# A change to a kernel

A Trainium2 kernel in raw Bass. Each change is traced through the code before it is run; then its result is given, and at the end why.

## The inputs

From the reference program:

~~~python
D_MODEL = 1024
BATCH = 1
SEQ = 512
DEPTH = 2
N_POOL_LAYERS = DEPTH // 2
N_ATTN_LAYERS = DEPTH - N_POOL_LAYERS
POOL_WINDOWS = (2, 4, 8, 16)
N_POOL_GROUPS = len(POOL_WINDOWS)
POOL_GROUP_DIM = D_MODEL // N_POOL_GROUPS
BRANCHES = ((128, 1), (512, 4), (2048, 16))
N_BRANCHES = len(BRANCHES)
HEAD_DIM = 64
N_HEADS = D_MODEL // HEAD_DIM
D_ATTN = N_HEADS * HEAD_DIM
ATTN_BLOCK = 128
D_FF = 2816
CONV_WIDTH = 3
EPS = 1e-6
ADA_SCALE = 0.5
CHUNK = 64
HEAD_DIM_2 = 128
MIX_WIDTH = D_MODEL
RET_WIDTH = MIX_WIDTH // 2
SB_WIDTH = MIX_WIDTH - RET_WIDTH
N_RET_HEADS = RET_WIDTH // HEAD_DIM_2
N_SB_HEADS = SB_WIDTH // HEAD_DIM_2
D_FF_2 = ((8 * D_MODEL // 3 + 255) // 256) * 256
SB_BLOCK = 128
ROPE_BASE = 10000.0
IN_WIDTHS = (RET_WIDTH, RET_WIDTH, RET_WIDTH, RET_WIDTH, SB_WIDTH, SB_WIDTH, SB_WIDTH)
IN_WIDTH = sum(IN_WIDTHS)
IN_SPLITS = tuple(int(c) for c in np.cumsum(IN_WIDTHS)[:-1])
_drawn_inputs = setup_inputs
def setup_inputs(seed=0):
    out = dict(first_inputs(seed))
    for name, value in second_inputs(seed + 1).items():
        if name != "x":
            out[name + "_2"] = value
    return out
def setup_inputs(seed=0):
    import zlib
    import numpy as np
    out = dict(_drawn_inputs(seed))
    spreads = {}
    factors = {'kv_norm_g': 4.282,
     'kv_ada_b': 5.988,
     'ffn_conv_b': 6.619,
     'ret_norm_g_2': 5.876,
     'sb_norm_g_2': 3.352,
     'norm2_g_2': 3.292,
     'final_g_2': 2.865}
    for name, (base, spread) in spreads.items():
        noise = np.random.default_rng([zlib.crc32(name.encode()), seed]).standard_normal(out[name].shape)
        drawn = base * np.exp(spread * noise) if base else spread * noise
        out[name] = __import__('jax').numpy.asarray(drawn.astype(out[name].dtype))
    for name, factor in factors.items():
        out[name] = (out[name] * factor).astype(out[name].dtype)
    return out
~~~

## The kernel

This version passes the check below. Parts that the changes do not touch are left out, as marked.

~~~python
import math
import numpy as np
import concourse.bass as bass
from concourse import mybir
F32 = mybir.dt.float32
F32R = mybir.dt.float32r
ALU = mybir.AluOpType
ACT = mybir.ActivationFunctionType
AX_X = mybir.AxisListType.X
D, S, F, KC, FC, HC = 1024, 512, 2816, 8, 22, 11
NEG = -1.0e30
EPS = 1e-6
# ... lines 13 to 18 left out
def plan():
# ... lines 20 to 42 left out
    shift, scale = ada("ada_w", 0, 0, list(range(8))), ada("ada_w", 0, 8, list(range(8, 16)))
# ... lines 44 to 52 left out
    first = ffn(("ffn_w_up", 0), ("ffn_w_up", FC), "ffn_w_down", 0)
# ... lines 54 to 127 left out
POOL0, FFN0, ATT0, WO0, FFN1, IN0, OUT0, FFN2, IN1, OUT1, FFN3 = (0, 17, 77, 149, 157, 217, 245, 253, 313, 341, 349)
# ... lines 129 to 132 left out
RES = {"pool": 0, FFN0: 11, WO0: 30, FFN1: 41, OUT0: 57, FFN2: 65, OUT1: 81, FFN3: 89}
# ... lines 134 to 151 left out
def mm_at(t):
    if t in POOL_IN:
        return 5 + POOL_IN.index(t)
    return t + 1 if t < 4 else 15 if t in POOL_GRP else t + 7
def banks():
    every, n, of = (0, 1, 2, 3, 4, 5, 6), 0, {}
    def take(key, among=every):
        nonlocal n
        n += 1
        of[key] = among[n % len(among)]
# ... lines 162 to 169 left out
        for key, n in zip(keys, among):
# ... lines 171 to 176 left out
    for t in range(FFN0 + 3, ATT0 - 3):
        take(t)
    place(halves(ATT0 - 3, 2, "norm2") + list(range(ATT0, ATT0 + 3)), (5, 6, 0, 1, 5, 6, 7, 2, 3, 4))
    for t in range(ATT0 + 3, WO0):
        take(t, (0, 1))
    for t in range(WO0, WO0 + 3):
        take(t, (0, 1, 4))
    for t in range(WO0 + 3, FFN1 - 3):
        take(t, (2, 3, 5, 6, 7))
    place(halves(FFN1 - 3, 3, "norm3") + list(range(FFN1, FFN1 + 3)), (0, 1, 2, 3, 4, 5, 7, 6, 0, 1))
    for t in range(FFN1 + 3, IN0):
        take(t)
# ... lines 189 to 197 stand in the diff
    return of
def blocks(m):
    return (1 if m == 0 else 2), (1 if m < 2 else 2)
# ... lines 201 to 207 left out
def turn_banks():
    order = []
# ... lines 210 to 222 left out
BANK = banks()
# ... lines 224 to 227 left out
        self.engine, self.met = engine, {}
    def wait_ge(self, sem, value):
        if value > self.met.get(id(sem), 0):
            self.engine.wait_ge(sem, value)
            self.met[id(sem)] = value
class Core:
    def __init__(self, nc, stream, cd, colsd, xt, basd, attd, retd, out):
# ... lines 235 to 241 left out
        self.H1H, self.H1L = at("H1H", 18432, 4096, F32R), at("H1L", 35072, 4096, F32R)
# ... lines 243 to 248 left out
        self.PS = [nc.alloc_psum_tensor(f"PS{i}", [128, 512], F32) for i in range(8)]
# ... lines 250 to 287 left out
        self.HH, self.HL = at("H2Hc", 115456, 4096, F32R), at("H2Lc", 132096, 4096, F32R)
        self.RT = at("RT", 148480, 3072)
        self.Q = [at(f"Q{i}", 160768 + 2048 * i, 512) for i in range(3)]
        self.K = [at(f"K{i}", 166912 + 2048 * i, 512) for i in range(3)]
        self.G = [at(f"G{i}", 173056 + 2048 * i, 512) for i in range(2)]
        self.W = [at("WS", 177152, 2048), at("WR", 219136, 2048)]
        self.CT, self.MU = at("CT", 227328, 4), at("MU", 227392, 16)
        self.TMP = {"k": at("TMP0", 185344, 512), "q": at("TMP1", 187392, 512)}
        self.AA, self.SPL = at("AA", 189440, 1280), at("SPL", 194560, 1280)
        self.SPH, self.SPO = at("SPH", 199680, 1280, F32R), at("SPO", 204800, 1280, F32R)
        self.KR = at("KR", 209920, 256, F32R)
        self.OB = [at(f"OB{i}", 210944 + 2048 * i, 512) for i in range(2)]
        self.OC = [at(f"OC{i}", 215040 + 2048 * i, 512) for i in range(2)]
        self.ONES = self.ONE128[:, :]
        self.IDENT, self.STRICT, self.MEANS = self.BAS[:, 0:128], self.BAS[:, 384:512], self.BAS[:, 512:576]
        self.ONE, self.EPSC = self.KON[:, 0:1], self.KON[:, 1:2]
# ... lines 304 to 313 left out
        self.hi, self.lod, self.mm = sem("hi"), sem("lod"), sem("mm")
# ... lines 315 to 318 left out
        self.res, self.xh, self.xl = sem("res"), sem("xh"), sem("xl")
# ... lines 320 to 325 left out
        self.qk, self.vf, self.vt, self.vv, self.s1, self.b4, self.ex, self.nd = (
            sem(n) for n in ("qk", "vf", "vt", "vv", "s1", "b4", "ex", "nd"))
# ... lines 328 to 330 left out
        self.kr, self.turn, self.tmp1, self.tmp2, self.rot, self.sinp, self.rq = (
            sem(n) for n in ("kr", "turn", "tmp1", "tmp2", "rot", "sinp", "rq"))
        self.sexp, self.mx, self.sqk, self.g0 = (sem(n) for n in ("sexp", "mx", "sqk", "g0"))
        self.vw, self.turned, self.ct, self.ws, self.wr = (sem(n) for n in ("vw", "turned", "ct", "ws", "wr"))
        self.zr, self.rd, self.ro, self.oo_r, self.rsq, self.gs = (
            sem(n) for n in ("zr", "rd", "ro", "oo_r", "rsq", "gs"))
        self.zs, self.abs, self.lnp, self.spl, self.zf, self.msk, self.sph, self.spo = (
            sem(n) for n in ("zs", "abs", "lnp", "spl", "zf", "msk", "sph", "spo"))
        self.lat, self.laf, self.wex, self.wst, self.so, self.oo_s, self.ssq = (
            sem(n) for n in ("lat", "laf", "wex", "wst", "so", "oo_s", "ssq"))
        self.fmm, self.fln, self.frs, self.fy, self.fg, self.fh, self.fl = (
            sem(n) for n in ("fmm", "fln", "frs", "fy", "fg", "fh", "fl"))
# ... lines 343 to 347 left out
    def mod(self, first, n=8):
# ... lines 349 to 368 left out
def chunk(buf, k):
    return buf[:, 512 * k:512 * k + 512]
# ... lines 371 to 376 left out
def residue(ap, r, n):
    return ap[:, 0:128 * n].rearrange("p (m r j) -> p m r j", r=4, j=32)[:, :, r, :]
def apart(ap, m, g):
# ... lines 380 to 388 stand in the diff
    return buf[:, :].rearrange("p (h y d) -> p y h d", h=4, y=4)[:, y]
def pe_program(c):
    nc, q = c.nc, Queue(c.nc.tensor)
    PS = c.PS
    free = {}
    def vacate(b):
        if b in free:
            q.wait_ge(*free[b])
    def mm(out, weights, moving, start, stop):
        return nc.tensor.matmul(out, weights, moving, start=start, stop=stop, skip_group_check=True)
# ... lines 399 to 403 left out
    def gemm(t, H, L, ready, freed, mid=None, order=None):
        b, n = BANK[t], UNITS[TILES[t][0]][2][TILES[t][1]][3]
        order = order or tuple(range(n))
# ... lines 407 to 415 left out
        free[b] = freed
# ... lines 417 to 425 left out
        free[b] = freed
    def group(t0, inputs, freed, order=tuple(range(8)), split=4, hook=None):
        for n, k in enumerate(order[:split]):
            for x in range(3):
                H, L, ready = inputs[x]
                if n == 0:
                    q.wait_ge(*c.low(t0 + x))
                    vacate(BANK[t0 + x])
                q.wait_ge(*ready(k))
                three(PS[BANK[t0 + x]][:, :], t0 + x, 128 * k, chunk(H, k), chunk(L, k), n == 0, False)
                if hook:
                    hook(3 * n + x)
        for x in range(3):
            H, L, ready = inputs[x]
            for k in order[split:]:
                q.wait_ge(*ready(k))
                ins = three(PS[BANK[t0 + x]][:, :], t0 + x, 128 * k, chunk(H, k), chunk(L, k), False, k == order[-1])
            ins.then_inc(c.mm, 1)
            free[BANK[t0 + x]] = freed[x]
# ... lines 445 to 448 left out
    def norm(v, b):
# ... lines 450 to 454 left out
        mm(PS[b][:, :], c.ONES, c.squared(v, 7)[:, :], False, True).then_inc(c.nmm, 1)
        free[b] = (c.nln, NORMN[v] + 1)
    def half_norm(v, b, part):
# ... lines 458 to 461 left out
        mm(PS[b][:, 0:256], c.ONES, part_of(c.squared(v, 7), 0, part), False, True).then_inc(c.nmm, 1)
        free[b] = (c.nln, NORMN[v] + 1 + part)
    def halves(t, H, L, v, bank, first, order=None):
        n = UNITS[TILES[t][0]][2][TILES[t][1]][3]
        order = order or tuple(range(n))
# ... lines 467 to 479 left out
    def entry(t0, H, L, ready, v, bank, freed):
        def some(x, part, k):
# ... lines 482 to 507 left out
    def split(first):
# ... lines 509 to 517 left out
        ins = mm(PS[b][:, :], c.ONES, chunk(c.PM, k), k == 0, k == 7)
    ins.then_inc(c.nmm, 1)
    free[b] = (c.nln, 1)
# ... lines 521 to 536 left out
        free[x] = (c.pu, x + 1)
# ... lines 538 to 552 left out
    for n in range(5):
        gemm(9 + n, c.H1H, c.H1L, lambda k: (c.gol, late_first.index(k) + 1), (c.res, RES["pool"] + n + 1),
             order=late_first)
# ... lines 556 to 591 left out
        free[b] = (c.vv, 3 * p + x + 1)
    def scores(p, m):
        i, u = p % 2, 4 * p + m
        QT, KT = c.QT[i], c.KT[i]
        n, w = blocks(m)
        q.wait_ge(c.qk, 6 * p + 6)
        for hh in range(2):
            po, b = slice(64 * hh, 64 * hh + 64), 2 + hh
            vacate(b)
            mm(PS[b][:, 0:128 * n], QT[po, 128 * m:128 * m + 128], KT[po, 128 * (m + 1 - n):128 * m + 128], True, True)
        for g in (1, 2):
            for r in range(4):
                for hh in range(2):
                    po, o = slice(64 * hh, 64 * hh + 64), 512 * g + 128 * m + 32 * r
                    out = apart(PS[2 + hh][32 * r:32 * r + 32, :], m, g)
                    keys = residue(KT[po, 512 * g:512 * g + 512], r, 2 * w)
                    ins = mm(out, QT[po, o:o + 32], keys, False, True)
                    if g == 2 and r == 3:
                        ins.then_inc(c.s1, 1)
                        free[2 + hh] = (c.b4, 2 * u + hh + 1)
    def turn_p(p, m):
        u = 4 * p + m
        n, w = blocks(m)
        tiles = [c.SB[u % 2][:, 512 * hh + 128 * x:512 * hh + 128 * x + 128] for x in range(n, n + w) for hh in range(2)]
        tiles += [c.SB[u % 2][:, 512 * hh + 128 * x:512 * hh + 128 * x + 128] for hh in range(2) for x in range(n)]
        q.wait_ge(c.nd, 2 * u + 2)
        for x in range(sets(m)):
            b = TURN["p", u, x]
            vacate(b)
            turn4(b, tiles[4 * x:4 * x + 4], c.tr)
            free[b] = (c.ptd, turned(u + 1)[1]) if x else (c.pta, u + 1)
    def values(p, i):
        u, VV = 4 * p + 2 * i, c.VV[p % 2]
        both = c.PT[:, :].rearrange("p (i n) -> p i n", i=2)
        w = blocks(2 * i)[1]
        q.wait_ge(c.pta, u + 2)
        q.wait_ge(c.ptd, turned(u + 2)[1])
        q.wait_ge(c.vv, 3 * p + 1 + w)
        vacate(5)
        for j in range(2):
            m = 2 * i + j
            n = blocks(m)[0]
            for x in range(n):
                for hh in range(2):
                    o, t = 128 * (m + 1 - n + x) + 64 * hh, 1024 * j + direct(m, hh, x)
                    mm(PS[5][64 * hh:64 * hh + 64, 128 * j:128 * j + 128], VV[:, o:o + 64], c.PT[:, t:t + 128],
                       j == x == 0, False)
        for x in range(w):
            for r in range(4):
                for hh in range(2):
                    o, t = 512 * (x + 1) + 128 * r + 64 * hh, dilated(hh, x) + 32 * r
                    out = PS[5][64 * hh:64 * hh + 64, 0:256].rearrange("p (i n) -> p i n", i=2)
                    ins = mm(out[:, :, 32 * r:32 * r + 32], VV[:, o:o + 64], both[:, :, t:t + 32], False, x == w - 1)
        ins.then_inc(c.pv, 1)
        free[5] = (c.ot, 2 * p + i + 1)
    for t in range(72):
        p, x = divmod(t, 9)
        if p and x in (0, 2, 4, 7):
            turn_p(p - 1, {0: 0, 2: 1, 4: 2, 7: 3}[x])
        elif p and x in (3, 8):
            values(p - 1, x // 8)
        def mid(k):
            if k == 2:
# ... lines 655 to 657 left out
                    turn_v(p, 0)
                if x == 7:
# ... lines 660 to 665 stand in the diff
        if PAIR_TILES[x][2] == "q":
            gemm(ATT0 + t, c.H1H, c.H1L, hq, freed, mid)
        else:
            gemm(ATT0 + t, c.AH, c.AL, hkv, freed, mid)
# ... lines 670 to 702 stand in the diff
        h = 4 * l + x
        vacate(5)
        q.wait_ge(c.wr, 4 * l + 4)
        for y in range(4):
            q.wait_ge(c.rd, 4 * h + y + 1)
            o = 512 * x + 128 * y
            ins = mm(PS[5][:, 128 * y:512], c.W[1][:, o:o + 128], c.AA[:, OFF[y]:OFF[y] + WID[y]],
                     y == 0, y == 3)
        ins.then_inc(c.ro, 1)
        free[5] = (c.oo_r, h + 1)
# ... lines 713 to 752 stand in the diff
        turn4(7, [c.SG[:, 128 * y:128 * y + 128] for y in range(4)], c.turned)
        free[7] = (c.ct, l + 1)
    def value_tiles(l, t0, kind):
        for j in range(4):
# ... lines 757 to 760 left out
            elif kind == 0 and j == 3:
                factor(l)
            for y, b in enumerate(VBK[kind]):
                if j == 0:
                    vacate(b)
                for i in range(2):
                    k = 2 * j + i
                    q.wait_ge(*split(16 * l)(k))
# ... lines 769 to 778 left out
    def both():
        norm(4, 7)
        q.wait_ge(c.ssum2, 7)
        vacate(6)
        mm(PS[6][:, :], c.ONES, c.SG[:, :], True, True).then_inc(c.nmm2, 1)
        free[6] = (c.t0, 1)
    for l, first, out, f, ffn0 in ((0, IN0, OUT0, 2, FFN2), (1, IN1, OUT1, 3, FFN3)):
        value_tiles(l, first, 0)
        value_tiles(l, first + 4, 1)
        for t in range(20):
            x, ph = divmod(t, 5)
            if x and ph == 1:
# ... lines 791 to 808 stand in the diff
            gemm(first + 8 + t, c.H1H, c.H1L, split(16 * l), freed, mid)
        s3(l, 3)
# ... lines 811 to 813 left out
        def hook(n):
            if n == 3:
                finish(l, 3, 0)
                r2(l, 3)
# ... lines 818 to 824 stand in the diff
    half_norm(8, BANK["last"], 1)
def act_program(c):
    nc, q = c.nc, Queue(c.nc.scalar)
    PS = c.PS
# ... lines 829 to 831 left out
    def act(out, src, fn=ACT.Copy, **kw):
        return nc.scalar.activation(out, src, fn, **kw)
    def prep(t):
        nonlocal made
        while made <= min(t, NTILE - 1):
            u, j = TILES[made]
            o, n = sum(words(x) for x in UNITS[u][2][:j]), words(UNITS[u][2][j])
            q.wait_ge(c.raw[PLACE[u] % 2], 16 * (PLACE[u] // 2 + 1))
            q.wait_ge(c.mm, mm_at(made - 3) if made >= SPLIT + 3 else mm_at(3))
            act(c.WH[made % 3][:, 0:n], c.RAW[PLACE[u] % 2][:, o:o + n]).then_inc(c.hi, 1)
            made += 1
    def square(v, k, second=False):
        if second:
# ... lines 845 to 847 left out
            act(out[:, :], c.xk(k), ACT.Square, scale=c.cols("final_g", k)).then_inc(c.sq2, 1)
# ... lines 849 to 857 left out
        act(c.squared(v, k)[:, :], c.xk(k), ACT.Square, scale=1.0).then_inc(c.sq, 1)
    def half_square(v, k, part, first):
        q.wait_ge(c.res, first + nth(v, k, part))
        q.wait_ge(c.nmm, NORMN[v])
        q.wait_ge(c.ssum, SUMN[v] + (added(v, k - 2, part) if k - 2 >= 8 - HALVED[v] else k - 2))
        act(part_of(c.squared(v, k), 0, part), part_of(c.XT, k, part), ACT.Square, scale=1.0).then_inc(c.sq, 1)
    def root(v, b, out):
        q.wait_ge(c.nmm, NORMN[v] + 1)
        q.wait_ge(c.kon, 1)
        act(out[:, :], PS[b][:, :], ACT.Ln, bias=c.EPSC, scale=1.0 / D).then_inc(c.nln, 1)
        q.wait_ge(c.nln, NORMN[v] + 1)
        act(out[:, :], out[:, :], ACT.Exp, scale=-0.5).then_inc(c.nrs, 1)
    def half_root(v, b, out, part):
        q.wait_ge(c.nmm, NORMN[v] + 1 + part)
        out = part_of(out, 0, part)
        act(out, PS[b][:, 0:256], ACT.Ln, bias=c.EPSC, scale=1.0 / D).then_inc(c.nln, 1)
        q.wait_ge(c.nln, NORMN[v] + 1 + part)
        act(out, out, ACT.Exp, scale=-0.5).then_inc(c.nrs, 1)
# ... lines 876 to 879 left out
    def high(a, v, gains, shift):
        def make(part, k):
# ... lines 882 to 884 left out
            act(part_of(c.H1H, k, part), c.NORM[v]["T"][e % 3][:, 0:256], ACT.Identity,
                scale=c.AB[:, gains + k:gains + k + 1], bias=c.mod(shift + k, 1)).then_inc(c.nh, 1)
# ... lines 887 to 909 left out
    def split_x(k, gains, freed):
        q.wait_ge(c.mm, freed)
        act(chunk(c.H1H, k), c.xk(k), scale=gains[:, k:k + 1]).then_inc(c.xh, 1)
# ... lines 913 to 917 left out
    for k in range(8):
        q.wait_ge(c.d_x[k // 2], 16)
        act(chunk(c.PM, k), c.xk(k), ACT.Square).then_inc(c.sq, 1)
# ... lines 921 to 925 left out
    for i, n in enumerate(POOLED):
        b = n - 3 if i < 5 else BANK[POOL_IN[n]]
        q.wait_ge(c.mm, 4 if i < 5 else mm_at(POOL_IN[n]))
# ... lines 929 to 933 left out
    for e, g in enumerate(GROUPS):
        for d in range(2):
            n = 2 * g + d
            q.wait_ge(c.mm, mm_at(POOL_IN[2]) + 2 * e + d + 1)
            act(chunk(c.H1H, n), PS[BANK["grp", d, g]][:, :], scale=c.cols("pool_scale", n)).then_inc(c.goh, 1)
# ... lines 939 to 942 left out
    def ffn(f, t0, v=None, late=None, gains=None):
# ... lines 944 to 947 left out
        for half in range(2):
            for jj in range(HC):
# ... lines 950 to 956 left out
                if f < 2:
                    q.wait_ge(c.mm, mm_at(ta))
                    q.wait_ge(c.gl, n - 2 if jj > 1 else 0)
                    act(c.Y[f][i][:, :], PS[BANK[ta]][:, :], ACT.Identity,
                        scale=c.cols("ffn_conv_w", f * 66 + 44 + j), bias=c.cols("ffn_conv_b", f * 22 + j)
# ... lines 962 to 969 left out
                if half and jj == 0:
                    q.wait_ge(c.mm, mm_at(t0 + 29))
                act(chunk(c.GH[f], jj), SI[:, :]).then_inc(c.gh, 1)
            if half:
                table("natural_log_exp")
            for n in range({0: 5, 3: 6}.get(f, 8) if half else 8):
# ... lines 976 to 978 left out
                q.wait_ge(c.res, RES[t0] + 8 + n + 1)
# ... lines 980 to 982 left out
                if f == 3:
                    act(c.xk(n), c.xk(n), scale=c.cols("final_g_2", n)).then_inc(c.gained, 1)
# ... lines 985 to 989 left out
    def for_kv(part, k):
        q.wait_ge(c.gain, 7)
        q.wait_ge(c.at, 8 * part + k + 1)
        act(part_of(c.AH, k, part), part_of(c.AT, k, part), ACT.Identity, scale=c.AB[:, 24 + k:25 + k],
            bias=c.mod(96 + k, 1)).then_inc(c.ah1, 1)
# ... lines 995 to 1003 left out
    def v_copy(p, x):
        q.wait_ge(c.vt, 3 * p + x + 1)
        q.wait_ge(c.pv, 2 * p - 2)
        act(chunk(c.VV[p % 2], x), PS[TURN["v", p, x]][:, :]).then_inc(c.vv, 1)
    def exps(p, m):
        u, w = 4 * p + m, 128 * sum(blocks(m))
        for hh in range(2):
            z = 8 * (u % 2) + 4 * hh
            sb = c.SB[u % 2][:, 512 * hh:512 * hh + w]
            q.wait_ge(c.mx, 2 * u + hh + 1)
            act(sb, sb, ACT.Exp, bias=c.STAT[:, z + 1:z + 2], scale=1.0, accum_out=c.STAT[:, z + 2:z + 3]
                ).then_inc(c.ex, 1)
    def p_copy(p, m):
        u = 4 * p + m
        q.wait_ge(c.tr, turned(u)[0] + 1)
        q.wait_ge(c.pv, u // 2)
        o = 1024 * (u % 2)
        act(c.PT[:, o:o + 512], PS[TURN["p", u, 0]][:, :]).then_inc(c.pta, 1)
# ... lines 1022 to 1028 left out
    def out_high(k):
        q.wait_ge(c.ot, 2 * k + 2)
        q.wait_ge(c.mm, mm_at(ATT0 + 68))
        act(chunk(c.H1H, k), chunk(c.OT, k)).then_inc(c.oh, 1)
    for t in range(72):
# ... lines 1034 to 1036 left out
        elif p and x in (3, 8):
# ... lines 1038 to 1045 left out
        elif p and x in (0, 2, 5):
            exps(p - 1, {0: 1, 2: 2, 5: 3}[x])
        g, what = PAIR_TILES[x][1:]
        q.wait_ge(c.mm, mm_at(ATT0 + t))
        if what == "v":
            q.wait_ge(c.vt, 3 * p if g else 3 * p - 2)
            q.wait_ge(c.al0, 8)
            P = PS[BANK[ATT0 + t]][:, :]
# ... lines 1054 to 1056 left out
            else:
                act(blocked(c.VF[:, :]), ordered(P)).then_inc(c.vf, 1)
        else:
# ... lines 1060 to 1075 stand in the diff
    exps(7, 3)
    p_copy(7, 3)
    o_copy(7, 1)
    out_high(7)
    for n in range(3):
        prep(WO0 + 3 + n)
    for n in range(5):
        prep(WO0 + n + 2)
        q.wait_ge(c.res, RES[WO0] + n + 1)
        square(3, n)
    edge(3, BANK["norm3"], RES[WO0], FFN1, c.NORM[3]["R"], high(2, 3, 32, 72))
# ... lines 1087 to 1108 stand in the diff
            a = c.AA[:, OFF[y]:OFF[y] + WID[y]]
            q.wait_ge(c.laf, 4 * h + 4 - y)
            act(a, a, ACT.Exp).then_inc(c.wex, 1)
# ... lines 1112 to 1118 stand in the diff
        q.wait_ge(c.ro, h + 1)
        q.wait_ge(c.fl, 2 * h)
        act(c.OB[1][:, :], PS[5][:, :]).then_inc(c.oo_r, 1)
        q.wait_ge(c.oo_r, h + 1)
        act(c.OC[1][:, :], c.OB[1][:, :], ACT.Square).then_inc(c.rsq, 1)
    def gate(h):
        table("silu")
        g = c.G[h % 2]
        q.wait_ge(c.g0, h + 1)
        act(g[:, :], g[:, :], ACT.Silu).then_inc(c.gs, 1)
# ... lines 1129 to 1141 stand in the diff
        q.wait_ge(c.ct, l + 1)
        for y in range(4):
            q.wait_ge(c.vw, 6 * l + min(y, 2) + 1)
            q.wait_ge(c.mm, mm_at(first + 3) if y == 3 else 0)
            act(values_of(c.W[0], y), by_head(PS[VBK[0][y]][:, :]), scale=c.CT[:, y:y + 1]).then_inc(c.ws, 1)
    def both():
# ... lines 1148 to 1150 left out
        act(T, T, ACT.Ln, bias=c.EPSC, scale=1.0 / D).then_inc(c.sstep, 1)
        q.wait_ge(c.sstep, 1)
        act(T, T, ACT.Exp, scale=-0.5).then_inc(c.t2, 1)
    for l, first, out, f, ffn0 in ((0, IN0, OUT0, 2, FFN2), (1, IN1, OUT1, 3, FFN3)):
        prep(first + 2)
        q.wait_ge(c.mm, mm_at(first - 1))
        act(c.KR[:, :], c.BAS[:, 128:384]).then_inc(c.kr, 1)
        for t in range(8):
            prep(first + t + 2)
            if t == 1:
                if l == 0:
                    both()
                else:
                    q.wait_ge(c.gl, 66)
                    q.wait_ge(c.sp, 22)
# ... lines 1166 to 1204 stand in the diff
            prep(out + n + 2)
            q.wait_ge(c.res, RES[out] + n + 1)
            square(5 + 2 * l, n)
            split_x(n, c.cols("norm2_g_2", 8 * l, 8), mm_at(out - 1))
# ... lines 1209 to 1214 left out
    last = RES[FFN3] + 8
    for part in range(2):
# ... lines 1217 to 1222 left out
        for k in (6, 7):
            x = part_of(c.XT, k, part)
            q.wait_ge(c.sq, SQN[8] + nth(8, k, part))
            act(x, x, scale=c.cols("final_g_2", k)).then_inc(c.gained, 1)
def dve_program(c):
    nc, q = c.nc, Queue(c.nc.vector)
    PS = c.PS
# ... lines 1230 to 1240 left out
    def modulation():
        nonlocal adas
        first = UNITS[ada[adas]][1]
# ... lines 1244 to 1247 left out
        for n in range(2):
            src = AR[:, 1024 * n:1024 * n + 1024]
            bias = c.cols("ada_b", first + n) if first < 96 else c.cols("kv_ada_b", first - 96 + n)
# ... lines 1251 to 1254 left out
    def prep(t):
        nonlocal made
        while made <= min(t, NTILE - 1):
            u, j = TILES[made]
            while made >= FFN0 and adas < len(ada) and ada[adas] < u:
                modulation()
            o, n, i = sum(words(x) for x in UNITS[u][2][:j]), words(UNITS[u][2][j]), made % 3
            q.wait_ge(c.hi, made + 1 - SPLIT)
            q.wait_ge(c.mm, mm_at(made - 3) if made >= SPLIT + 3 else mm_at(3))
            tt(c.WL[i][:, 0:n], c.RAW[PLACE[u] % 2][:, o:o + n], c.WH[i][:, 0:n].bitcast(F32), ALU.subtract
               ).then_inc(c.lod, 1)
            made += 1
    def gains(n, first, name, i, scale, count=8):
# ... lines 1268 to 1314 left out
        S = part_of(c.SS, 0, part)
# ... lines 1316 to 1355 left out
    def residual(first, n, t, gate=None):
# ... lines 1357 to 1412 left out
    def ffn(f, t0, v=None, gate=None, gains=None):
# ... lines 1414 to 1417 left out
        for half in range(2):
            for jj in range(HC):
# ... lines 1420 to 1430 left out
                else:
                    q.wait_ge(c.mm, mm_at(ta))
                    q.wait_ge(c.nrs, NORMN[6 if f == 2 else 8])
                    tt(SI[:, :], PS[BANK[ta]][:, :], c.SG[:, :], ALU.mult).then_inc(c.sa, 1)
                prep(ta + 3)
                q.wait_ge(c.mm, mm_at(ta + 1))
# ... lines 1437 to 1440 left out
                tt(SI[:, :], SI[:, :], PS[BANK[ta + 1]][:, :], ALU.mult).then_inc(c.gm, 1)
                q.wait_ge(c.gh, n)
                tt(chunk(c.GL[f], jj), SI[:, :], chunk(c.GH[f], jj).bitcast(F32), ALU.subtract).then_inc(c.gl, 1)
# ... lines 1444 to 1462 left out
    def kv_root(e):
        part, k = divmod(e, 8)
        q.wait_ge(c.nrs, NORMN[2] + 1 + part)
        q.wait_ge(c.res, RES[FFN0] + 8 + nth(2, 7, part))
# ... lines 1467 to 1480 left out
    for k in range(8):
        q.wait_ge(c.av0, k + 1)
        tt(chunk(c.H1L, k), c.AV0[k % 6][:, :], chunk(c.H1H, k).bitcast(F32), ALU.subtract).then_inc(c.al0, 1)
        if k in (1, 4):
            prep(ATT0 + 3 + k // 3)
    def scores(p, m):
        u = 4 * p + m
        n, w = blocks(m)
        q.wait_ge(c.al0, 8)
        q.wait_ge(c.tr, turned(u - 1)[0] if u else 0)
        q.wait_ge(c.d_att, 16)
        for hh in range(2):
            sb = c.SB[u % 2][:, 512 * hh:512 * hh + 512]
            q.wait_ge(c.s1, 2 * u + hh + 1)
            stt(sb[:, 0:128 * n], c.ATT[:, 256 - 128 * n:256], float(SL[0][2 * p + hh]), PS[2 + hh][:, 0:128 * n],
                ALU.mult, ALU.add)
            for g in (1, 2):
                o = 96 + 160 * g + 96 - 32 * m
                ins = stt(apart(sb, m, g), c.ATT[:, o:o + 64 * w].rearrange("p (m j) -> p m j", j=32),
                          float(SL[g][2 * p + hh]), apart(PS[2 + hh], m, g), ALU.mult, ALU.add)
            ins.then_inc(c.b4, 1)
        for hh in range(2):
            o, z = 512 * hh, 8 * (u % 2) + 4 * hh
            q.wait_ge(c.b4, 2 * u + hh + 1)
            step(nc.vector.tensor_reduce(c.STAT[:, z:z + 1], c.SB[u % 2][:, o:o + 128 * (n + w)], AX_X, ALU.max))
            nc.vector.tensor_scalar(c.STAT[:, z + 1:z + 2], c.STAT[:, z:z + 1], -1.0, None, ALU.mult
                                    ).then_inc(c.mx, 1)
    def weights(p, m):
        u, w = 4 * p + m, 128 * sum(blocks(m))
        for hh in range(2):
            z = 8 * (u % 2) + 4 * hh
            sb = c.SB[u % 2][:, 512 * hh:512 * hh + w]
            q.wait_ge(c.ex, 2 * u + hh + 1)
            step(nc.vector.reciprocal(c.STAT[:, z + 3:z + 4], c.STAT[:, z + 2:z + 3]))
            nc.vector.tensor_scalar(sb, sb, c.STAT[:, z + 3:z + 4], None, ALU.mult).then_inc(c.nd, 1)
    def p_copy(p, m):
        u = 4 * p + m
        if sets(m) == 1:
            return
        n = 128 * (2 * sum(blocks(m)) - 4)
        q.wait_ge(c.tr, turned(u)[0] + 2)
        q.wait_ge(c.pv, u // 2)
        o = 1024 * (u % 2) + 512
        nc.vector.tensor_copy(c.PT[:, o:o + n], PS[TURN["p", u, 1]][:, 0:n]).then_inc(c.ptd, 1)
    def out_low(k):
        q.wait_ge(c.oh, k + 1)
        tt(chunk(c.H1L, k), chunk(c.OT, k), chunk(c.H1H, k).bitcast(F32), ALU.subtract).then_inc(c.old, 1)
    for t in range(72):
        p, x = divmod(t, 9)
        if p and x in (0, 2, 4, 7):
            p_copy(p - 1, {0: 0, 2: 1, 4: 2, 7: 3}[x])
        prep(ATT0 + t + 2)
        if x == 7:
            scores(p, 0)
        elif p and x in (0, 2, 5):
            scores(p - 1, {0: 1, 2: 2, 5: 3}[x])
        elif x == 8:
# ... lines 1538 to 1552 stand in the diff
    for n in range(3):
        prep(WO0 + 3 + n)
    for n in range(5):
        prep(WO0 + n + 2)
        residual(RES[WO0], n, WO0 + n, 64)
        add_square(3, n)
    edge(3, RES[WO0], 64, FFN1, over_root(2, 3, RES[WO0]), shifted(2, 3, 32, 72), low_half(2, 3))
# ... lines 1560 to 1563 left out
    def both():
# ... lines 1565 to 1567 left out
        tt(T, c.SS[:, :], PS[6][:, :], ALU.mult).then_inc(c.t0, 1)
        q.wait_ge(c.t0, 1)
# ... lines 1570 to 1597 stand in the diff
            q.wait_ge(c.wex, 4 * h + 4 - y)
            tt(a, a, c.STRICT, ALU.mult).then_inc(c.wst, 1)
        later(3)
        for y in (2, 1, 0):
            later(y)
# ... lines 1603 to 1609 stand in the diff
            b, c0 = SBK[y]
            tt(c.AA[:, OFF[y]:OFF[y] + WID[y]], PS[b][:, c0:c0 + WID[y]],
               c.RT[:, 512 * (h % 4):512 * (h % 4) + WID[y]], ALU.mult).then_inc(c.rd, 1)
    def values_out(l, first):
        q.wait_ge(c.ct, l + 1)
        for y in range(4):
            P, mu, ct = by_head(PS[VBK[1][y]][:, :]), c.MU[:, 4 * y:4 * y + 4], c.CT[:, y:y + 1]
            q.wait_ge(c.vw, 6 * l + 3 + min(y, 2) + 1)
            q.wait_ge(c.mm, mm_at(first + 7) if y == 3 else 0)
            step(nc.vector.tensor_reduce(mu, P, AX_X, ALU.add))
            step(nc.vector.tensor_scalar(mu, mu, ct, 1.0 / 128, ALU.mult, ALU.mult))
# ... lines 1621 to 1628 stand in the diff
        if r:
# ... lines 1630 to 1635 stand in the diff
        for t in range(28):
            x, ph = divmod(t - 8, 5)
            h = 4 * l + x
            if t >= 8 and ph == 3:
# ... lines 1640 to 1644 left out
            if t < 8:
                if t == 1 and l == 0:
                    both()
                elif t == 5:
# ... lines 1649 to 1653 left out
                elif t == 7:
                    values_out(l, first)
                continue
# ... lines 1657 to 1666 stand in the diff
            n = 2 * x + ph // 2
            q.wait_ge(c.mm, mm_at(first + t))
            if n >= 3 and ph < 4:
                q.wait_ge(c.so if n % 2 else c.ro, 4 * l + (n - 3) // 2 + 1)
            if ph in (0, 1):
                stt((c.Q if ph else c.K)[n % 3][:, :], P, 128.0 ** -0.5 if ph else 1.0, c.SG[:, :], ALU.mult, ALU.mult
                    ).then_inc(c.sqk, 1)
            elif ph in (2, 3):
# ... lines 1675 to 1687 stand in the diff
            prep(out + n + 2)
            residual(RES[out], n, out + n)
# ... lines 1690 to 1693 left out
    def left(k, part):
        half_residual(RES[FFN3] + 8, k, NTILE - 8 + k, part, None, 8)
# ... lines 1696 to 1700 left out
    for part in range(2):
# ... lines 1702 to 1704 left out
        q.wait_ge(c.res, RES[FFN3] + 8 + nth(8, 7, part))
# ... lines 1706 to 1709 left out
def pool_program(c):
# ... lines 1711 to 1715 left out
    nc.gpsimd.memset(c.EPSC, EPS).then_inc(c.kon, 1)
    for k in (0, 2, 4, 6):
        q.wait_ge(c.oh, k + 1)
        tt(chunk(c.H1L, k), chunk(c.OT, k), chunk(c.H1H, k).bitcast(F32), ALU.subtract).then_inc(c.olp, 1)
    for l in range(2):
        for x in range(4):
            h = 4 * l + x
            for n, (what, bufs) in enumerate((("k", c.K), ("q", c.Q))):
                dst, tp = bufs[(2 * x + 1) % 3][:, :], c.TMP[what][:, :]
                q.wait_ge(c.tmp2, 2 * h + n + 1)
                q.wait_ge(c.turn, l + 1)
                tt(tp, tp, c.SIN, ALU.mult).then_inc(c.sinp, 1)
                q.wait_ge(c.rot, 2 * h + n + 1)
                q.wait_ge(c.sinp, 2 * h + n + 1)
                tt(dst, dst, tp, ALU.add).then_inc(c.rq, 1)
# ... lines 1731 to 1734 left out
def sp_program(c):
    nc, q = c.nc, Queue(c.nc.sync)
    def load(u):
# ... lines 1738 to 1740 left out
        elif UNITS[u][0] == "main":
            dst, sem = c.RAW[n % 2], c.raw[n % 2]
            if n >= 2:
                for t, (v, _) in enumerate(TILES):
                    if UNITS[v][0] == "main" and PLACE[v] == n - 2:
                        q.wait_ge(*(c.low(t) if t >= SPLIT else (c.mm, mm_at(t))))
# ... lines 1747 to 1761 left out
    after = {TILES[t][0]: t for t in (ATT0 + 5, IN0 + 5, IN1 + 5)}
    for u in range(6, len(UNITS)):
# ... lines 1764 to 1767 left out
        elif u in after:
            q.wait_ge(c.mm, mm_at((IN0 if after[u] == IN0 + 5 else IN1) - 1))
# ... lines 1770 to 1805 left out
    ins = {k: np.asarray(v) for k, v in inputs.items()}
# ... lines 1807 to 1815 left out
~~~

## The check

Each version is built for the chip and then run in the instruction-level simulator with its race detector on. The run must end, and the outputs must be finite and agree with the reference within bounds. A version can fail by a data race, a semaphore race, a deadlock, NaN or inf, wrong values, a read of memory that it has not written, or a refusal by the build. The simulator fills memory that was never written with NaN and refuses most reads of bytes that still belong to an earlier tile.

## Change 1, to the kernel above

~~~diff
--- before.py
+++ after.py
@@ -189,9 +189,9 @@
     for first, out, ffn, end in ((IN0, OUT0, FFN2, IN1), (IN1, OUT1, FFN3, NTILE)):
         place(range(first + 8, out), (0, 1) * 10)
         for t in range(out, out + 3):
-            take(t, (0, 1, 3))
+            take(t, (0, 1, 6))
         for t in range(out + 3, ffn):
-            take(t, (2, 4, 5, 6, 7))
+            take(t, (2, 3, 4, 5, 7))
         for t in range(ffn, min(end, NTILE - 2)):
             take(t)
     place(halves(NTILE - 2, 8, "last"), (0, 1, 2, 3, 7))
@@ -380,9 +380,9 @@
     n, w = blocks(m)
     return ap[:, 128 * n:128 * (n + w)].rearrange("p (m g j) -> p m g j", g=2, j=32)[:, :, g - 1, :]
 OFF, WID = (0, 512, 896, 1152), (512, 384, 256, 128)
-SBK = ((2, 0), (3, 0), (4, 0), (3, 384))
-LBK = ((5, 0), (6, 0), (7, 0), (6, 384))
-VBK = ((2, 3, 4, 5), (0, 1, 6, 7))
+SBK = ((2, 0), (3, 0), (4, 0), (4, 256))
+LBK = ((5, 0), (6, 0), (7, 0), (7, 256))
+VBK = ((3, 4, 5, 2), (0, 1, 6, 7))
 def by_head(ap):
     return ap.rearrange("p (h d) -> p h d", h=4)
 def values_of(buf, y):
@@ -660,6 +660,8 @@
                     scores(p, 0)
                 elif p and x in (0, 2, 5):
                     scores(p - 1, {0: 1, 2: 2, 5: 3}[x])
+                elif t == 71:
+                    scores(7, 1)
         if t < 3:
             continue
         freed = (c.vf, t + 1 - qk_at(t)) if PAIR_TILES[x][2] == "v" else (c.qk, qk_at(t))
@@ -670,33 +672,31 @@
     turn_p(7, 0)
     turn_v(7, 1)
     turn_v(7, 2)
-    scores(7, 1)
+    scores(7, 2)
     def tail(n):
-        if n == 9:
-            values(7, 0)
-        elif n in (7, 15, 20):
-            turn_p(7, {7: 1, 15: 2, 20: 3}[n])
-            if n == 20:
-                values(7, 1)
-        elif n in (8, 16):
-            scores(7, {8: 2, 16: 3}[n])
+        if n in (1, 8, 13):
+            turn_p(7, {1: 1, 8: 2, 13: 3}[n])
+        elif n == 2:
+            scores(7, 3)
+        elif n in (5, 16):
+            values(7, n // 16)
     def ho(k):
         return (c.old if k % 2 else c.olp, k // 2 + 1)
-    group(WO0, [(c.H1H, c.H1L, ho)] * 3, [(c.res, RES[WO0] + n + 1) for n in range(3)], split=7, hook=tail)
+    group(WO0, [(c.H1H, c.H1L, ho)] * 3, [(c.res, RES[WO0] + n + 1) for n in range(3)], split=6, hook=tail)
     for n in range(3, 5):
         gemm(WO0 + n, c.H1H, c.H1L, ho, (c.res, RES[WO0] + n + 1))
     halves(WO0 + 5, c.H1H, c.H1L, 3, BANK["norm3"], RES[WO0])
     ffn(1, FFN1, None, (3, BANK["norm3"]))
-    def products(l, x, K, Q, done):
-        for y in range(4):
+    def products(K, Q, order, done):
+        for y in order:
             b, c0 = SBK[y]
             vacate(b)
-            ins = mm(PS[b][:, c0:c0 + WID[y]], K[:, 128 * y:128 * y + 128], Q[:, 128 * y:512], c0 == 0, True)
-        ins.then_inc(done, 1)
+            mm(PS[b][:, c0:c0 + WID[y]], K[:, 128 * y:128 * y + 128], Q[:, 128 * y:512],
+               y < 2 or y == (3 if order[0] else 2), True).then_inc(done, 1)
     def r1(l, x):
         h, n = 4 * l + x, (2 * x + 1) % 3
         q.wait_ge(c.rq, 2 * h + 2)
-        products(l, x, c.K[n], c.Q[n], c.zr)
+        products(c.K[n], c.Q[n], (0, 1, 2, 3), c.zr)
         for y in (0, 1, 2, 3):
             free[SBK[y][0]] = (c.rd, 4 * h + y + 1)
     def r2(l, x):
@@ -713,40 +713,39 @@
     def s1(l, x):
         h, n = 4 * l + x, 2 * x % 3
         q.wait_ge(c.sqk, 2 * h + 2)
-        products(l, x, c.K[n], c.Q[n], c.zs)
-        for y in (0, 1, 2, 3):
-            free[SBK[y][0]] = (c.zf, 4 * h + y + 1)
+        products(c.K[n], c.Q[n], (3, 2, 1, 0), c.zs)
+        for y in (3, 2, 1, 0):
+            free[SBK[y][0]] = (c.zf, 4 * h + 4 - y)
     def s2(l, x):
         h = 4 * l + x
         q.wait_ge(c.kr, l + 1)
         for y in (3, 2, 1, 0):
             b, c0 = LBK[y]
             vacate(b)
-            for j in range(y, 4):
-                q.wait_ge(c.spo, 4 * h + j + 1)
+            for j in range(3, y - 1, -1):
+                q.wait_ge(c.spo, 4 * h + 4 - j)
                 out, key = PS[b][:, c0 + 128 * (j - y):c0 + WID[y]], c.UNEGR if j == y else c.NONESR
-                mm(out, key, c.SPH[:, OFF[j]:OFF[j] + WID[j]], j == y and y != 1, j == 3)
-                ins = mm(out, key, c.SPO[:, OFF[j]:OFF[j] + WID[j]], False, j == 3)
+                mm(out, key, c.SPH[:, OFF[j]:OFF[j] + WID[j]], j == 3 and y != 2, j == y)
+                ins = mm(out, key, c.SPO[:, OFF[j]:OFF[j] + WID[j]], False, j == y)
             ins.then_inc(c.lat, 1)
         for y in (3, 2, 1, 0):
             free[LBK[y][0]] = (c.laf, 4 * h + 4 - y)
     def s3(l, x):
         h = 4 * l + x
-        vacate(2)
+        vacate(5)
         q.wait_ge(c.ws, 4 * l + 4)
         for y in (3, 2, 1, 0):
             q.wait_ge(c.wst, 4 * h + 4 - y)
             o = 512 * x + 128 * y
-            ins = mm(PS[2][:, 128 * y:512], c.W[0][:, o:o + 128], c.AA[:, OFF[y]:OFF[y] + WID[y]], y == 3, y == 0)
+            ins = mm(PS[5][:, 128 * y:512], c.W[0][:, o:o + 128], c.AA[:, OFF[y]:OFF[y] + WID[y]], y == 3, y == 0)
         ins.then_inc(c.so, 1)
-        free[2] = (c.oo_s, h + 1)
+        free[5] = (c.oo_s, h + 1)
     def finish(l, x, r):
         n = 8 * l + 2 * x + r
-        b = 6 if r else 7
         q.wait_ge(c.rsq if r else c.ssq, 4 * l + x + 1)
-        vacate(b)
-        mm(PS[b][:, :], c.ONES, c.OC[r][:, :], True, True).then_inc(c.fmm, 1)
-        free[b] = (c.fln, n + 1)
+        vacate(7)
+        mm(PS[7][:, :], c.ONES, c.OC[r][:, :], True, True).then_inc(c.fmm, 1)
+        free[7] = (c.fln, n + 1)
     def factor(l):
         q.wait_ge(c.nrs if l else c.fac, NORMN[7] if l else 1)
         vacate(7)
@@ -791,18 +790,16 @@
                 r1(l, x - 1)
             elif x and ph == 2:
                 r2(l, x - 1)
-            elif x and ph == 3:
-                finish(l, x - 1, 1)
             def mid(k):
-                if k != 4:
-                    return
-                if x and ph == 0:
+                if x and ph == 0 and k == 4:
                     s3(l, x - 1)
-                elif x and ph == 1:
+                elif x and ph == 1 and k == 4:
                     finish(l, x - 1, 0)
-                elif ph == 2:
+                elif ph == 2 and k == 4:
+                    if x:
+                        finish(l, x - 1, 1)
                     s1(l, x)
-                elif ph == 4:
+                elif ph == 4 and k == 2:
                     s2(l, x)
             h = 4 * l + x
             freed = ((c.sqk, 2 * h + 1), (c.sqk, 2 * h + 2), (c.rot, 2 * h + 1), (c.rot, 2 * h + 2), (c.g0, h + 1))[ph]
@@ -818,7 +815,7 @@
             elif n == 8:
                 finish(l, 3, 1)
         group(out, [(c.HH, c.HL, mixed)] * 3, [(c.res, RES[out] + n + 1) for n in range(3)],
-              (4, 0, 5, 1, 6, 2, 7, 3), 7, hook)
+              (4, 0, 5, 1, 6, 2, 7, 3), 6, hook)
         for n in range(3, 8):
             gemm(out + n, c.HH, c.HL, mixed, (c.res, RES[out] + n + 1))
         ffn(f, ffn0, split(16 * l + 8), None, lambda k: norm(5 + 2 * l, 7) if k == 2 else None)
@@ -1060,16 +1057,17 @@
             q.wait_ge(c.pv, 2 * p - 2)
             act(blocked(chunk((c.QT if what == "q" else c.KT)[p % 2], g)), ordered(PS[BANK[ATT0 + t]][:, :]),
                 scale=0.125 if what == "q" else 1.0).then_inc(c.qk, 1)
-        if t >= 69:
+        if t in (69, 70):
             out_high(2 * (t - 69))
             out_high(2 * (t - 69) + 1)
+    prep(WO0 + 2)
     p_copy(7, 0)
+    exps(7, 1)
     v_copy(7, 1)
     v_copy(7, 2)
-    out_high(6)
-    prep(WO0 + 2)
-    exps(7, 1)
     p_copy(7, 1)
+    for k in (4, 5, 6):
+        out_high(k)
     exps(7, 2)
     o_copy(7, 0)
     p_copy(7, 2)
@@ -1087,22 +1085,21 @@
     table("silu")
     q.wait_ge(c.gain, 9)
     ffn(1, FFN1, 4, gains=c.AB[:, 0:8])
-    def s1_ahead(h):
-        q.wait_ge(c.zs, h + 1)
+    def s1(h, some):
         q.wait_ge(c.ro, h)
-        for y in range(4):
-            b, c0 = SBK[y]
-            act(c.AA[:, OFF[y]:OFF[y] + WID[y]], PS[b][:, c0:c0 + WID[y]], ACT.Abs).then_inc(c.abs, 1)
-        for y in range(4):
+        for y in some:
+            (b, c0), n = SBK[y], 4 * h + 4 - y
             a = c.AA[:, OFF[y]:OFF[y] + WID[y]]
-            q.wait_ge(c.abs, 4 * h + y + 1)
+            q.wait_ge(c.zs, max(n, 4 * h + 2))
+            act(a, PS[b][:, c0:c0 + WID[y]], ACT.Abs).then_inc(c.abs, 1)
+            q.wait_ge(c.abs, n)
             act(a, a, ACT.Exp, scale=-1.0).then_inc(c.sexp, 1)
-            q.wait_ge(c.sexp, 4 * h + y + 1)
+            q.wait_ge(c.sexp, n)
             act(a, a, ACT.Ln, bias=c.ONE).then_inc(c.lnp, 1)
-    def s1(h):
+    def s1_high(h):
         q.wait_ge(c.lat, 4 * h)
-        for y in range(4):
-            q.wait_ge(c.msk, 4 * h + y + 1)
+        for y in (3, 2, 1, 0):
+            q.wait_ge(c.msk, 4 * h + 4 - y)
             act(c.SPH[:, OFF[y]:OFF[y] + WID[y]], c.SPL[:, OFF[y]:OFF[y] + WID[y]]).then_inc(c.sph, 1)
     def s2(h):
         for y in (3, 2, 1, 0):
@@ -1112,7 +1109,7 @@
     def s3(h):
         q.wait_ge(c.so, h + 1)
         q.wait_ge(c.fl, 2 * h - 1)
-        act(c.OB[0][:, :], PS[2][:, :]).then_inc(c.oo_s, 1)
+        act(c.OB[0][:, :], PS[5][:, :]).then_inc(c.oo_s, 1)
         q.wait_ge(c.oo_s, h + 1)
         act(c.OC[0][:, :], c.OB[0][:, :], ACT.Square).then_inc(c.ssq, 1)
     def r2(h):
@@ -1129,13 +1126,14 @@
         table("natural_log_exp")
     def finish(h, r):
         n = 2 * h + r
-        OB, OC = c.OB[r], c.OC[r]
+        OC = c.OC[r]
         q.wait_ge(c.fmm, n + 1)
-        act(OC[:, :], PS[6 if r else 7][:, :], ACT.Ln, bias=c.EPSC, scale=1.0 / 128).then_inc(c.fln, 1)
+        act(OC[:, :], PS[7][:, :], ACT.Ln, bias=c.EPSC, scale=1.0 / 128).then_inc(c.fln, 1)
         q.wait_ge(c.fln, n + 1)
         act(OC[:, :], OC[:, :], ACT.Exp, scale=-0.5).then_inc(c.frs, 1)
-        q.wait_ge(c.fg if r else c.fy, h + 1 if r else n + 1)
-        act(chunk(c.HH, h % 4 if r else 4 + h % 4), OB[:, :]).then_inc(c.fh, 1)
+    def head_high(h, r):
+        q.wait_ge(c.fg if r else c.fy, h + 1 if r else 2 * h + 1)
+        act(chunk(c.HH, h % 4 if r else 4 + h % 4), c.OB[r][:, :]).then_inc(c.fh, 1)
     def values_out(l, first):
         q.wait_ge(c.turned, l + 1)
         act(c.CT[:, :], PS[7][:, :].rearrange("p (y t) -> p y t", y=4)[:, :, 0]).then_inc(c.ct, 1)
@@ -1166,39 +1164,47 @@
                     root(6, 7, c.SG)
             elif t == 3:
                 values_out(l, first)
+        def turned_pair(t, h, ph):
+            tp, b = c.TMP["k" if ph == 2 else "q"], BANK[first + 8 + t]
+            q.wait_ge(c.mm, mm_at(first + 8 + t))
+            q.wait_ge(c.rq, 2 * h - 3 + ph)
+            act(tp[0:64, :], PS[b][64:128, :]).then_inc(c.tmp1, 1)
+            act(tp[64:128, :], PS[b][0:64, :]).then_inc(c.tmp2, 1)
         for t in range(20):
             x, ph = divmod(t, 5)
             h = 4 * l + x
             if ph == 1 and x:
                 gate(h - 1)
             elif ph == 3:
-                s1(h)
+                s1_high(h)
             prep(first + 8 + t + 2)
             if ph == 0 and x:
                 s3(h - 1)
             elif ph == 1 and x:
                 finish(h - 1, 0)
+                head_high(h - 1, 0)
             elif ph == 2:
                 if x:
                     r2(h - 1)
-                s1_ahead(h)
-            elif ph == 3 and x:
-                finish(h - 1, 1)
+                    finish(h - 1, 1)
+                s1(h, (3, 2))
+                if x:
+                    head_high(h - 1, 1)
+                turned_pair(t, h, 2)
+                s1(h, (1, 0))
+            elif ph == 3:
+                turned_pair(t, h, 3)
             elif ph == 4:
                 s2(h)
-            if ph in (2, 3):
-                tp, b = c.TMP["k" if ph == 2 else "q"], BANK[first + 8 + t]
-                q.wait_ge(c.mm, mm_at(first + 8 + t))
-                q.wait_ge(c.rq, 2 * h - 3 + ph)
-                act(tp[0:64, :], PS[b][64:128, :]).then_inc(c.tmp1, 1)
-                act(tp[64:128, :], PS[b][0:64, :]).then_inc(c.tmp2, 1)
         prep(out + 2)
         h = 4 * l + 3
         s3(h)
         gate(h)
         finish(h, 0)
+        head_high(h, 0)
         r2(h)
         finish(h, 1)
+        head_high(h, 1)
         for n in range(3):
             prep(out + 3 + n)
         for n in range(8):
@@ -1538,15 +1544,18 @@
             weights(p, 0)
         elif p and x in (1, 3, 6):
             weights(p - 1, {1: 1, 3: 2, 6: 3}[x])
-        if t >= 69:
+        if t in (69, 70):
             out_low(2 * (t - 69) + 1)
+    scores(7, 1)
+    prep(WO0 + 2)
+    weights(7, 1)
     p_copy(7, 0)
-    prep(WO0 + 2)
-    scores(7, 1)
-    for r in (1, 2):
-        weights(7, r)
-        p_copy(7, r)
-        scores(7, r + 1)
+    scores(7, 2)
+    p_copy(7, 1)
+    out_low(5)
+    weights(7, 2)
+    scores(7, 3)
+    p_copy(7, 2)
     weights(7, 3)
     p_copy(7, 3)
     out_low(7)
@@ -1570,28 +1579,27 @@
         tt(T, T, c.SS[:, :], ALU.mult).then_inc(c.t1, 1)
         q.wait_ge(c.t2, 1)
         tt(c.SG[:, :], T, c.SS[:, :], ALU.mult).then_inc(c.fac, 1)
-    def s1(h):
-        q.wait_ge(c.abs, 4 * h + 4)
+    def s1(h, some):
         q.wait_ge(c.lat, 4 * h)
-        for y in range(4):
-            b, c0 = SBK[y]
+        for y in some:
+            (b, c0), n = SBK[y], 4 * h + 4 - y
             z, a, s = PS[b][:, c0:c0 + WID[y]], c.AA[:, OFF[y]:OFF[y] + WID[y]], c.SPL[:, OFF[y]:OFF[y] + WID[y]]
-            q.wait_ge(c.lnp, 4 * h + y + 1)
+            q.wait_ge(c.lnp, n)
             stt(s, z, 0.0, a, ALU.max, ALU.add).then_inc(c.spl, 1)
-            q.wait_ge(c.spl, 4 * h + y + 1)
+            q.wait_ge(c.spl, n)
             tt(a, z, s, ALU.subtract).then_inc(c.zf, 1)
-            q.wait_ge(c.zf, 4 * h + y + 1)
+            q.wait_ge(c.zf, n)
             tt(s[:, 0:128], s[:, 0:128], c.STRICT, ALU.mult).then_inc(c.msk, 1)
     def s1_low(h):
-        for y in range(4):
+        for y in (3, 2, 1, 0):
             o = slice(OFF[y], OFF[y] + WID[y])
-            q.wait_ge(c.sph, 4 * h + y + 1)
+            q.wait_ge(c.sph, 4 * h + 4 - y)
             tt(c.SPO[:, o], c.SPL[:, o], c.SPH[:, o].bitcast(F32), ALU.subtract).then_inc(c.spo, 1)
     def s2(h):
         def later(y):
             b, c0 = LBK[y]
             a = c.AA[:, OFF[y]:OFF[y] + WID[y]]
-            q.wait_ge(c.lat, 4 * h + (3 if y == 3 else 4 - y))
+            q.wait_ge(c.lat, 4 * h + max(2, 4 - y))
             tt(a, a, PS[b][:, c0:c0 + WID[y]], ALU.add).then_inc(c.laf, 1)
         def strict(y):
             a = c.AA[:, OFF[y]:OFF[y] + 128]
@@ -1603,7 +1611,7 @@
             strict(y + 1)
         strict(0)
     def r1(h):
-        q.wait_ge(c.zr, h + 1)
+        q.wait_ge(c.zr, 4 * h + 4)
         q.wait_ge(c.d_ret, 16 * (h // 4 + 1))
         q.wait_ge(c.so, h + 1)
         for y in range(4):
@@ -1621,8 +1629,7 @@
             stt(values_of(c.W[1], y), P, ct, mu.unsqueeze(2).broadcast_to([128, 4, 128]), ALU.mult, ALU.subtract
                 ).then_inc(c.wr, 1)
     def finish(h, r):
-        n = 2 * h + r
-        OB, out = c.OB[r][:, :], h % 4 if r else 4 + h % 4
+        n, OB = 2 * h + r, c.OB[r][:, :]
         q.wait_ge(c.frs, n + 1)
         stt(OB, OB, c.cols("ret_norm_g_2" if r else "sb_norm_g_2", h), c.OC[r][:, :], ALU.mult, ALU.mult
             ).then_inc(c.fy, 1)
@@ -1630,6 +1637,8 @@
             q.wait_ge(c.fy, n + 1)
             q.wait_ge(c.gs, h + 1)
             tt(OB, OB, c.G[h % 2][:, :], ALU.mult).then_inc(c.fg, 1)
+    def head_low(h, r):
+        n, OB, out = 2 * h + r, c.OB[r][:, :], h % 4 if r else 4 + h % 4
         q.wait_ge(c.fh, n + 1)
         tt(chunk(c.HL, out), OB, chunk(c.HH, out).bitcast(F32), ALU.subtract).then_inc(c.fl, 1)
     for l, first, out, f, ffn0 in ((0, IN0, OUT0, 2, FFN2), (1, IN1, OUT1, 3, FFN3)):
@@ -1657,10 +1666,13 @@
             if ph == 1 and x:
                 r1(h - 1)
                 finish(h - 1, 0)
+                head_low(h - 1, 0)
             elif ph == 2:
-                s1(h)
-            elif ph == 3 and x:
-                finish(h - 1, 1)
+                if x:
+                    finish(h - 1, 1)
+                s1(h, (3, 2))
+                if x:
+                    head_low(h - 1, 1)
             elif ph == 4:
                 s2(h)
             P = PS[BANK[first + t]][:, :]
@@ -1675,13 +1687,17 @@
                 q.wait_ge(c.tmp2, 2 * h + ph - 1)
                 q.wait_ge(c.turn, l + 1)
                 tt((c.K if ph == 2 else c.Q)[n % 3][:, :], P, c.COS, ALU.mult).then_inc(c.rot, 1)
+                if ph == 2:
+                    s1(h, (1, 0))
             else:
                 tt(c.G[h % 2][:, :], P, c.SG[:, :], ALU.mult).then_inc(c.g0, 1)
         prep(out + 2)
         h = 4 * l + 3
         r1(h)
         finish(h, 0)
+        head_low(h, 0)
         finish(h, 1)
+        head_low(h, 1)
         for n in range(3):
             prep(out + 3 + n)
         for n in range(8):
~~~

### Trace

1. Hunks in order.
- `banks()`: tiles out..out+2 take banks 0, 1, 6; the other out tiles take 2, 3, 4, 5, 7.
- `SBK` puts block 3 in bank 4 at column 256. `LBK` puts it in bank 7 at 256. `VBK[0]` is (3,4,5,2).
- PE attention tail: `scores(7,1)` moves into tile 71; the hooks become 1, 2, 5, 8, 13, 16; split is 6.
- PE `products`, `r1`, `s1`, `s2`, `s3`, `finish`: block order 3..0 in `s1` and `s2`, zr and zs count four per head, s3 goes to bank 5, both finishes to bank 7.
- PE tile loop: finish 1 moves inside ph 2, s2 to k == 2. The out group split is 6.
- ACT: tail order; `s1(h, some)` with Abs, Exp, Ln per block; `head_high`, `turned_pair`.
- DVE: tail order; `s1(h, some)` loses `q.wait_ge(c.abs, 4 * h + 4)`; `later` uses max(2, 4-y); `r1` waits zr 4h+4; `head_low`.

2. Do the output banks collide with the hooks? r1 uses 2, 3, 4; s3 and r2 use 5; finish uses 7. Group tiles on 0, 1, 6 are disjoint from these, and three consecutive `take` calls over three banks give three banks.

3. Do the blocks fit, and are the start flags right? WID[2] = 256 occupies bank 4 columns 0..255 and WID[3] = 128 occupies 256..383. With order (0,1,2,3), y=2 starts and y=3 does not; its bits are clear, so it overwrites. With (3,2,1,0), y=3 starts and y=2 overwrites columns 0..255. Both are sound under the Trainium skill's PSUM rule that a start clears the bank's bits and not its data.

4. PE s2. y=3 runs j=3 with start into bank 7 at 256. y=2 runs j=3 into 128..255 without start, then j=2 into 0..255: columns 128..255 add and 0..127 overwrite. y=1 starts at j=3 on 256..383 of bank 6, and j=2, j=1 widen it; y=0 likewise in bank 5. The spo counts 4h+4-j match `s1_low` in order 3,2,1,0. `later(3)` waits lat 4h+2, so PE has finished bank 7 before DVE reads it. free[7] ends as laf 4h+2, after both reads.

5. Banks 5 and 7 across a head. s2 leaves free[5] = laf 4h+4; s3 vacates it and leaves oo_s h+1; r2 vacates that and leaves oo_r; the next s2 waits for oo_r, given by ACT r2 in ph 2. Bank 7 goes laf, fln (finish 0), fln (finish 1), then s2. ACT reaches both finishes before s2, so no cycle forms.

6. Counts at h=0: zs rises 1..4 for y=3,2,1,0. ACT waits max(n, 2), so y=3 waits zs 2, when PE is done with bank 4. h=5: y=3 has n=21 and waits 22. h=7: y=0 waits 32. zr reaches 4h+4 before DVE r1. free[4] after s1 is zf 4h+2, for y=2. These agree.

7. Who reads bank 4 together? ACT in ph 2 runs `s1(h, (3, 2))`:
`act(a, PS[b][:, c0:c0 + WID[y]], ACT.Abs)`, Exp, then `act(a, a, ACT.Ln, bias=c.ONE).then_inc(c.lnp, 1)`.
For h=0, y=3: Abs reads bank 4 [256:384], and lnp becomes 1. ACT goes straight on to y=2, where zs 2 is already met, and Abs reads bank 4 [0:256].
DVE for y=3 waits only `q.wait_ge(c.lnp, n)` with n=1, then `stt(s, z, ...)` reads bank 4 [256:384], and `tt(a, z, s, ...)` reads it again.
Does any wait order DVE's y=3 reads against ACT's y=2 Abs? ACT waits for zs, abs and sexp there, none raised by DVE. DVE's lat 0, lnp 1 and spl 1 do not cover the y=2 Abs (abs 2). The removed wait for abs 4h+4 would have covered it. Nothing printed orders them.

8. Is a pair of reads a conflict? The Trainium skill's PSUM page counts reads against reads from two engines on one bank and quadrant as PSUM_COLLISION, disjoint columns included, with wrong data for colliding readers. Both accesses cover all 128 partitions. They are also close in time: lnp 1 wakes DVE just as ACT begins the 256-column Abs. The old ACT did all four Abs before the first Ln, so its first lnp came after every ACT read. Whether the race detector judges two reads is not visible in the printed lines.

9. The other pairs of s1. While DVE reads y=2 (bank 4), ACT does y=1 in bank 3 or the turned pair in bank 0 or 1. While DVE reads y=1 (bank 3), ACT does y=0 in bank 2. Those are distinct. For the turned tile, DVE waits `c.tmp2` before reading P.

10. SBUF in s1. AA block y is written by ACT, then by DVE after lnp. ACT waits ro h first, so PE r2(h-1) has read AA. SPL and SPH wait lat 4h, so PE s2(h-1) has read SPH and SPO. OB[0] is overwritten after fl 2h-1, OB[1] after fl 2h; `head_low` order 0 then 1 gives those numbers. fh follows the same order.

11. Deadlock in ph 2. PE finish 1 needs rsq from ACT r2, then s1 needs sqk 2h+2 from DVE ph 1. ACT finish 1 and s1(3,2) follow. DVE finish 1 needs frs and gs (gate in ph 1), then s1(3,2), then head_low waits fh, raised after ACT's (3,2); ACT's head_high waits fg, already given by DVE. The turned pair waits mm of the tile, DVE rot waits tmp2, then (1,0) runs on both. ACT s1_high in ph 3 waits msk 4h+4, given by then. No cycle.

12. Attention tail. PE scores(7,1) in tile 71 needs b4 of scores(7,0), made at t=70. ACT p_copy(7,0) needs turn_p(7,0), whose nd 58 comes at t=71. Hook 1 needs nd 60: DVE weights(7,1) needs exps(7,1), which follows p_copy(7,0). Hook 5 needs pta 30 and vv 23, both ahead of any later PE work. Hook 8 needs nd 62: DVE passes out_low(5), fed by out_high(5) after p_copy(7,1). DVE p_copy(7,2) needs pv 15, raised at hook 5. Hook 13 needs nd 64, after that. Hook 16 needs ptd and vv 24; bank 5 waits ot 15 from o_copy(7,0). Chunks 0..5 fall before the split, so ho(6) and ho(7) come after values(7,1). It drains. The body of `turn_banks` is left out; the relative order of turns is kept.

13. Weighing. Flags, counts, bank hand-offs and queue orders hold. What stands out is step 7: ACT's Abs of block 2 and DVE's reads of block 3 share bank 4 with no order, in all eight heads, first at layer 0, head 0. If reads are checked by bank, the run stops there as a PSUM bank conflict. If only pairs with a write count, the version should pass. The forecast is the bank conflict, with real doubt about read pairs.

Verdict before the run: it fails with a data race (chance of passing: 46 in 100).

### Result

The version failed with a data race.

~~~text
PsumBankConflict: PSUM bank conflict (core 0): DVE READ(PS4) and the earlier Activation READ(PS4) both use PSUM bank 4, partitions 0-31, and nothing orders them: the earlier instruction is Activation instruction #768 and engine DVE is only synchronized with Activation instructions through #767.
Prior Instruction I-16300 : ACT Activation out=[dt.float32@AA_167_set+896:[[1280, 128], [1, 256]]] in=[dt.float32@PS4_set:[[512, 128], [1, 256]], 0, 1, 0] func=ActivationFunctionType.Abs  update:S[abs]++1
Current Instruction I-20467 : DVE TensorScalarPtr wait:S[lnp]>=1 out=[dt.float32@SPL_168_set+1152:[[1280, 128], [1, 128]]] in=[dt.float32@PS4_set+256:[[512, 128], [1, 128]], 0, dt.float32@AA_167_set+1152:[[1280, 128], [1, 128]]] op0=AluOpType.max reverse0=False op1=AluOpType.add reverse1=False apply_transpose=False is_tensor_scalar_addr=False is_scalar_tensor_tensor=True is_tensor_tensor_scan=False negate_second_output=False  update:S[spl]++1
~~~

## Trying a fix

Step 7 found this fault. Activation #768 is head 0's Abs of block 2, columns 0 to 255 of PS4. The DVE instruction is the block 3 stt at column 256, released by lnp 1. It needs abs 4h+2 first.

~~~diff
--- before.py
+++ after.py
@@ -1585,4 +1585,5 @@
             (b, c0), n = SBK[y], 4 * h + 4 - y
             z, a, s = PS[b][:, c0:c0 + WID[y]], c.AA[:, OFF[y]:OFF[y] + WID[y]], c.SPL[:, OFF[y]:OFF[y] + WID[y]]
+            q.wait_ge(c.abs, max(n, 4 * h + 2))
             q.wait_ge(c.lnp, n)
             stt(s, z, 0.0, a, ALU.max, ALU.add).then_inc(c.spl, 1)
~~~

Abs of block 2 is the second abs count of each head, so every DVE read of bank 4 now follows both ACT reads. ACT reaches that Abs without any DVE result of the same head's blocks, so no cycle forms, and blocks 1 and 0 keep separate banks. The remaining risk is a later fault that the stop at head 0 hid, in the bank 5 and 7 hand-offs or in left-out lines. Chance of passing: 77 in 100.

The patched version passed the check.

The run confirms that the added `abs` wait, 4h+2 for block 3, clears the reported conflict and that the whole version passes in the simulator; the patched version was not run on a chip. The patch cures the fault. It gives up the overlap of DVE's block 3 reads with ACT's block 2 Abs. ACT could be mended instead, by issuing both Abs before the first Ln.

## Why change 1 failed

The rule is in the message and in the Trainium skill's PSUM page: two engines on one bank and quadrant need an order, even for reads of disjoint columns. Before the change blocks 1 and 3 shared bank 3, but all four Abs came before the first Ln, and DVE also waited for `abs` 4h+4. A chip would be harmed whenever the reads overlap. This kernel was not run on a chip.

The trace in hindsight. The forecast of a bank conflict was right. Step 7 decided it, and it holds: it set DVE's block 3 read against ACT's block 2 Abs and found that no printed wait orders them, and step 13 named head 0 of layer 0 as the first place.

The result settles the doubt in steps 8 and 13: the checker does judge two reads by bank. The printed PE lines bear out step 12's "the relative order of turns is kept", but which banks the turns take rests on the left-out body of `turn_banks`. The patched version passed with that tail unchanged, so the simulator found no deadlock there.

To carry over. When a change packs two blocks into one PSUM bank and turns an all-blocks pass into a per-block chain, check that the waits order every access of the first engine to that bank before or after each access of the second engine in the same quadrant, reads of other columns included. The semaphore that releases the second engine need not be the one that gives this order.
